# A change to a kernel

A Trainium2 kernel in Tile. Each change is traced through the code before it is run; then its result is given, and at the end why.

## The inputs

From the reference program:

~~~python
D_MODEL = 2048
BATCH = 1
SEQ = 256
DEPTH = 1
HEAD_DIM = 64
N_MIXERS = 4
HEADS_PER_MIXER = 8
GROUP_WIDTH = HEADS_PER_MIXER * HEAD_DIM
MIX_WIDTH = N_MIXERS * GROUP_WIDTH
N_HEADS_TOTAL = N_MIXERS * HEADS_PER_MIXER
SCALE = HEAD_DIM ** -0.5
REL_BUCKETS = 32
REL_MAX_DIST = 2048
DILATED_CONFIGS = ((128, 1), (512, 4), (2048, 16))
SWA_WINDOW = 128
SWA_KV_HEADS = 2
MOBA_BLOCK = 256
MOBA_TOPK = 3
NSA_KV_HEADS = 2
NSA_CMP_BLOCK = 32
NSA_CMP_STRIDE = 16
NSA_CMP_HIDDEN = 128
NSA_SLC_BLOCK = 64
NSA_SLC_TOPN = 16
NSA_WINDOW = 512
BAND_BLOCK = 128
QUERY_CHUNK = 64
N_EXPERTS = 16
N_EXPERT_GROUPS = 4
TOPK_GROUPS = 1
TOPK_EXPERTS = 2
D_EXPERT = 512
NORM_EPS = 1e-6
NEG_INF = -1e30
KV_B = SWA_KV_HEADS * HEAD_DIM
KV_D = NSA_KV_HEADS * HEAD_DIM
IN_COLS = sum(IN_SIZES)
kernel_name = "hybrid_parallel_heads_moe"
_drawn_inputs = setup_inputs
def setup_inputs(seed: int = 0) -> dict:
    key = jax.random.key(seed)
    ks = jax.random.split(key, 24)
    f32 = jnp.float32
    def nrm(k, shape, sc):
        return jax.random.normal(k, shape, f32) * sc
    D, E, F = D_MODEL, N_EXPERTS, D_EXPERT
    cin = NSA_CMP_BLOCK * HEAD_DIM
    return {
        "x": nrm(ks[0], (BATCH, SEQ, D), 1.0),
        "c": nrm(ks[1], (BATCH, D), 1.0),
        "rel_bias": nrm(ks[2], (REL_BUCKETS, N_HEADS_TOTAL), 0.5),
        "router_w": nrm(ks[3], (D, E), D ** -0.5),
        "router_bias": nrm(ks[4], (E,), 0.01),
        "norm1_g": 1.0 + nrm(ks[5], (DEPTH, D), 0.02),
        "norm2_g": 1.0 + nrm(ks[6], (DEPTH, D), 0.02),
        "ada_w": nrm(ks[7], (DEPTH, D, 6 * D), 0.3 * D ** -0.5),
        "ada_b": nrm(ks[8], (DEPTH, 6 * D), 0.02),
        "w_in": nrm(ks[9], (DEPTH, D, IN_COLS), D ** -0.5),
        "nsa_pe_k": nrm(ks[10], (DEPTH, NSA_CMP_BLOCK, HEAD_DIM), 0.5),
        "nsa_pe_v": nrm(ks[11], (DEPTH, NSA_CMP_BLOCK, HEAD_DIM), 0.5),
        "nsa_cmp_w1_k": nrm(ks[12], (DEPTH, cin, NSA_CMP_HIDDEN), cin ** -0.5),
        "nsa_cmp_w2_k": nrm(ks[13], (DEPTH, NSA_CMP_HIDDEN, HEAD_DIM), NSA_CMP_HIDDEN ** -0.5),
        "nsa_cmp_w1_v": nrm(ks[14], (DEPTH, cin, NSA_CMP_HIDDEN), cin ** -0.5),
        "nsa_cmp_w2_v": nrm(ks[15], (DEPTH, NSA_CMP_HIDDEN, HEAD_DIM), NSA_CMP_HIDDEN ** -0.5),
        "sinks": nrm(ks[16], (DEPTH, HEADS_PER_MIXER), 0.5),
        "mix_norm_g": 1.0 + nrm(ks[17], (DEPTH, N_MIXERS, GROUP_WIDTH), 0.02),
        "w_out": nrm(ks[18], (DEPTH, MIX_WIDTH, D), MIX_WIDTH ** -0.5),
        "exp_w_gate": nrm(ks[19], (DEPTH, E, D, F), D ** -0.5),
        "exp_w_up": nrm(ks[20], (DEPTH, E, D, F), D ** -0.5),
        "exp_w_down": nrm(ks[21], (DEPTH, E, F, D), F ** -0.5),
        "final_g": 1.0 + nrm(ks[22], (D,), 0.02),
    }
def setup_inputs(seed=0):
    import zlib
    import numpy as np
    out = dict(_drawn_inputs(seed))
    spreads = {}
    factors = {'norm1_g': 8.0,
     'norm2_g': 5.009,
     'nsa_pe_k': 5.829,
     'nsa_cmp_w2_k': 2.691,
     'sinks': 35.458,
     'mix_norm_g': 8.0,
     'final_g': 8.109}
    for name, (base, spread) in spreads.items():
        noise = np.random.default_rng([zlib.crc32(name.encode()), seed]).standard_normal(out[name].shape)
        drawn = base * np.exp(spread * noise) if base else spread * noise
        out[name] = __import__('jax').numpy.asarray(drawn.astype(out[name].dtype))
    for name, factor in factors.items():
        out[name] = (out[name] * factor).astype(out[name].dtype)
    return out
~~~

## The kernel

This version passes the check below. Parts that the changes do not touch are left out, as marked.

~~~python
import math
from contextlib import ExitStack
import ml_dtypes
import numpy as np
import concourse.bass as bass
import concourse.tile as tile
from concourse import mybir
from concourse._compat import with_exitstack
F32 = mybir.dt.float32
F32R = mybir.dt.float32r
BF = mybir.dt.bfloat16
I32 = mybir.dt.int32
AF = mybir.ActivationFunctionType
OP = mybir.AluOpType
AX = mybir.AxisListType
PSUM = bass.MemoryType.PSUM
D = 2048
S = 256
KC = D // 128
NE = 16
NP = NE // 2
F = 512
CAP = 64
VEC = {(n, b) for n in ("sc2", "g2") for b in range(4)}
TAIL = [("g2", b) for b in range(4)]
NEG = -1e30
EPS = 1e-6
TINY = float(np.finfo(np.float32).tiny)
MIX = {"A": 0, "B": 1, "C": 2, "D": 3}
# ... lines 30 to 36 stand in the diff
    dist = np.maximum(d, 0)
    with np.errstate(divide="ignore"):
        large = 16 + (np.log(np.maximum(dist, 1).astype(np.float32) / np.float32(16))
                      / np.float32(math.log(2048 / 16)) * np.float32(16)).astype(np.int32)
    bucket = np.where(dist < 16, dist, np.minimum(large, 31))
    onehot = ((np.arange(32)[:, None] == bucket[None, :]) & (d >= 0)[None, :]).astype(np.float32)
    count = ((d >= 0) & (d <= 128)).astype(int) + ((d >= 0) & (d % 4 == 0) & (d <= 512)) \
        + ((d >= 0) & (d % 16 == 0) & (d <= 2048))
    rows = [count == 0, (d < 0) | (d > 127), d < 0] + [count == 2] * 3 + [count == 3] * 3
    line = np.concatenate([onehot] * 3 + [np.stack(rows).astype(np.float32)]).astype(bf)
    extra = np.zeros((9, 32), np.float32)
    extra[0, 0:8] = NEG
    extra[1, 8:16] = NEG
# ... lines 50 to 58 left out
    ident = np.eye(128, dtype=np.float32)
# ... lines 60 to 69 left out
    iota = np.broadcast_to(np.arange(64, dtype=np.float32), (128, 64))
    consts = np.concatenate(
        [ident, upper, selm, sel24, ok.reshape(128, 32), cadd.reshape(128, 32), iota], axis=1)
    return {"k_line": line, "k_extra": extra, "k_const": np.ascontiguousarray(consts.astype(np.float32))}
class Slot:
    def __init__(self, pool, tag, parts, bufs):
        self.pool, self.tag, self.parts, self.bufs = pool, tag, parts, bufs
        self.given = self.done = 0
    def take(self, name):
        if self.given == 0:
            self.tile = self.pool.tile([128, UNIT * self.parts], F32, name=name, tag=self.tag, bufs=self.bufs)
        part = self.tile[:, UNIT * self.given:UNIT * self.given + UNIT]
        self.given += 1
        return part
class Stream:
    def __init__(self, nc, units, limit):
        self.nc, self.units, self.pos, self.limit = nc, units, 0, limit
        self.free, self.live = [], {}
    def add_slots(self, pool, names, parts=1, bufs=None):
        self.free += [s for n in names for s in [Slot(pool, n, parts, bufs)] for _ in range(parts)]
        self.pump()
    def pump(self):
        while self.free and self.pos < len(self.units):
            key, load = self.units[self.pos]
            if self.pos == self.limit:
                self.free = [s for s in self.free if s.parts == 1]
                self.limit = -1
                continue
            if key is None:
                load()
                self.pos += 1
                continue
            slot = self.free.pop(0)
            t = slot.take("u" + "".join(c for c in str(key) if c.isalnum()))
# ... lines 104 to 109 stand in the diff
        slot = self.live.pop(key)[1]
        slot.done += 1
        if slot.done == slot.parts:
            slot.given = slot.done = 0
            if slot.parts == 1 or self.limit >= 0:
                self.free += [slot] * slot.parts
        self.pump()
@with_exitstack
def hybrid_trunk_kernel(
    ctx: ExitStack, tc: tile.TileContext,
    x, ada_w, ada_b, w_in, w1k, w1v, w_out, exp_w_gate, exp_w_up, exp_w_down, final_g,
    pack_rows, pack_rows2, pack_cols, k_line, k_extra, k_const, out,
):
    nc = tc.nc
    V, A, P, G = nc.vector, nc.scalar, nc.tensor, nc.gpsimd
    mm = nc.tensor.matmul
# ... lines 126 to 130 left out
    def ada_units(col, key, n, kn):
        def mk(u):
            return lambda t: nc.sync.dma_start(
                t.rearrange("p (k n) -> p k n", k=kn), adaT[:, kn * u:kn * u + kn, col:col + n])
        return [((key, u), mk(u)) for u in range(KC // kn)]
    wtiles = [("D", "q", 0, 3840), ("D", "q", 1, 4096), ("D", "kdc", 0, 4352), ("D", "ks", 0, 4608),
              ("D", "kw", 0, 4864), ("D", "g", 0, 5120)]
# ... lines 138 to 141 left out
    def win_units(i):
        m, kind, j, col = wtiles[i]
        if kind == "g":
            return [((("w", i), 0), lambda t: nc.sync.dma_start(
                t[:, 0:384].rearrange("p (k n) -> p k n", k=KC), winT[:, :, col:col + 24]))]
        def mk(u):
            return lambda t: nc.sync.dma_start(
                t.rearrange("p (k n) -> p k n", k=4), winT[:, 4 * u:4 * u + 4, col:col + 256])
# ... lines 150 to 157 left out
    def pair_units(p):
# ... lines 159 to 164 left out
        return [((("gu", p), k, g), mkg(k, g)) for k in range(KC) for g in range(2)] \
            + [((("dn", p, n), f), mkd(n, f)) for n in range(4) for f in range(4)]
# ... lines 167 to 179 left out
    units = []
    for j in range(8):
        units += ada_tile(("sc1", j))
        if j == 0:
            units += [(None, lambda t=t: nc.sync.dma_start(xt[:, t, :], x[0, 128 * t:128 * t + 128, :])) for t in range(2)]
        units += [early_unit(2 * j)] + ada_tile(("sh1", j)) + [early_unit(2 * j + 1)]
        if NEARLY > 4 and j % 2:
            units.append(win_units(4)[j // 2])
    nphase0 = len(units)
# ... lines 189 to 198 left out
    for n, key in enumerate(wkeys):
        if n in (0, 2):
            order += [("w1", "kv"[n // 2], u) for u in range(2)]
        order.append(("w",) + key)
        while fi < len(akeys) and fi * (len(wkeys) - 1) < (n + 1) * len(akeys):
            order.append(("a",) + akeys[fi])
            fi += 1
    order += [("a",) + k for k in akeys[fi:]]
    for it in order:
        if it[0] == "w":
            units.append(win_units(it[1][1])[it[2]])
        elif it[0] == "w1":
            units.append(w1_units(it[1], {"k": w1k, "v": w1v}[it[1]])[it[2]])
        else:
            units.append(ada_block(it[1])[it[2]])
    order2, fi = [], 0
    akeys2 = [(k, u) for k in tail for u in range(8)]
    for i in range(32):
        order2.append(("o", i // 8, i % 8))
        while fi < len(akeys2) and fi * 31 < (i + 1) * len(akeys2):
            order2.append(("a",) + akeys2[fi])
            fi += 1
    order2 += [("a",) + k for k in akeys2[fi:]]
    for it in order2:
        units.append(wout_units(it[1])[it[2]] if it[0] == "o" else ada_block(it[1])[it[2]])
    for p in range(NP):
        units += pair_units(p)
    stream = Stream(nc, units, nphase0)
    const = ctx.enter_context(tc.tile_pool(name="const", bufs=1, side="left"))
    psum = ctx.enter_context(tc.tile_pool(name="psum", bufs=1, space=PSUM))
    ring1 = ctx.enter_context(tc.tile_pool(name="ring1", bufs=1, side="left", reuse_waits="tile"))
    attn_ctx = ctx.enter_context(ExitStack())
    attp = attn_ctx.enter_context(tc.tile_pool(name="attp", bufs=1, side="left", reuse_waits="tile"))
    h_ctx = ctx.enter_context(ExitStack())
    hp = h_ctx.enter_context(tc.tile_pool(name="hp", bufs=1, side="right", reuse_waits="tile"))
    def ps(tag, shape, name=None, dt=F32):
        return psum.tile(shape, dt, name=name or tag, tag=tag, bufs={"mm": 2, "S": 2, "PT": 2}.get(tag, 1))
    xt = const.tile([128, 2, D], F32, name="xt")
    rows = attp.tile([128, 128], F32, name="rows", tag="sq", bufs=2)
    nc.sync.dma_start(rows, pack_rows)
    ident = const.tile([128, 128], F32, name="ident")
    nc.sync.dma_start(ident, k_const[:, 0:128])
    kc = const.tile([128, 408], F32, name="kc")
# ... lines 242 to 246 left out
    pkc = const.tile([128, 280], F32, name="pkc")
# ... lines 248 to 251 left out
    A.dma_start(tabs[96:105, :], k_extra)
    stream.add_slots(ring1, [f"r{i}" for i in range(RING)])
    stream.add_slots(attp, ["qk", "qk"], 2, 2)
    ident = ident[:]
    upper, selm, sel24 = kc[:, 0:128], kc[:, 128:256], kc[:, 256:280]
    cok = kc[:, 280:312].rearrange("p (t n) -> p t n", t=2)
    cadd = kc[:, 312:344].rearrange("p (t n) -> p t n", t=2)
    iota = kc[:, 344:408]
    w2s = {"k": pk[:, 0:64], "v": pk[:, 64:128]}
    tab3 = pk[0:96, 128:160]
    rows2 = pk2[:]
    sink, rbias = pkc[:, 0:8], pkc[:, 8:24]
# ... lines 264 to 270 stand in the diff
        s = small([128, n], f"rs_s{n}")
        A.activation(s, v, AF.Sqrt)
        if not newton:
            V.reciprocal(dst, s)
            return
        r = small([128, n], f"rs_r{n}")
        V.reciprocal(r, s)
        t = small([128, n], f"rs_t{n}")
        V.tensor_tensor(t, r, r, OP.mult)
        V.tensor_tensor(t, t, v, OP.mult)
        V.tensor_scalar(t, t, -0.5, 1.5, OP.mult, OP.add)
        V.tensor_tensor(dst, r, t, OP.mult)
    rT = const.tile([128, 128], F32, name="rT")
    pt = ps("ada", [128, 128])
    P.transpose(pt, rows[:], ident)
    V.tensor_copy(rT, pt)
    cT = const.tile([128, 16], F32, name="cT")
    A.activation(cT, pt[:, 0:16], AF.Silu)
    abT, g1n = rT[:, 16:112], rT[:, 112:128]
    cB = const.tile([128, 16, 32], F32, name="cB")
    V.tensor_copy(cB, cT[:].unsqueeze(2).broadcast_to([128, 16, 32]))
    for o in (16, 64):
        V.tensor_scalar(abT[:, o:o + 16], abT[:, o:o + 16], 1.0, None, OP.add)
    gT = const.tile([128, 64], F32, name="gT")
    pt = ps("ada", [128, 64])
    P.transpose(pt, rows2, ident[0:64, 0:64])
# ... lines 297 to 301 left out
    r1 = attp.tile([96, 32], F32, name="tr1")
    V.tensor_copy(t1, tab3)
    V.tensor_tensor(r1, tab3, t1[:], OP.subtract)
    V.tensor_copy(t2, r1)
    V.tensor_tensor(r1, r1[:], t2[:], OP.subtract)
# ... lines 307 to 309 left out
    ssx = const.tile([128, 8], F32, name="ssx")
    vx = const.tile([128, 2], F32, name="vx")
    rx = const.tile([128, 2], F32, name="rx")
    rxb = attp.tile([128, 256], F32, name="rxb", tag="rb", bufs=1)
    xT = attp.tile([128, KC, 256], F32, name="xT", tag="oT")
    def norm1():
        for t in range(2):
            for q in range(4):
                junk = ps("S", [128, 512], name="junk")
                A.activation(junk, xt[:, t, 512 * q:512 * q + 512], AF.Square, accum_out=ssx[:, 4 * t + q:4 * t + q + 1])
        V.tensor_reduce(vx, ssx[:].rearrange("p (t q) -> p t q", t=2), AX.X, OP.add)
        V.tensor_scalar(vx, vx, 1.0 / D, EPS, OP.mult, OP.add)
        rsqrt(rx, vx[:], 2)
        pt = ps("pv", [128, 256])
        for t in range(2):
            dg = small([128, 128], "dg", bufs=2)
            V.tensor_scalar(dg, ident, rx[:, t:t + 1], None, OP.mult)
            mm(pt[:, 128 * t:128 * t + 128], ones[:], dg[:], start=True, stop=True)
        V.tensor_copy(rxb, pt)
    def ada_acc(key, us, acc, kn, width):
        if acc is None:
            acc = ps("ada", [128, width])
        for u in us:
            w = stream.get((key, u)).rearrange("p (k n) -> p k n", k=kn)
# ... lines 334 to 338 left out
        for u in us:
            stream.done((key, u))
# ... lines 341 to 343 left out
        A.copy(ev[:, 0:width], acc)
        return ev
    def ada_acc_v(key, u, acc):
        if acc is None:
            acc = small([128, 512], "ada_ev")
        w = stream.get((key, u)).rearrange("p (k n) -> p k n", k=2)
        for kk in range(2):
# ... lines 351 to 353 left out
            else:
                V.scalar_tensor_tensor(acc, w[:, kk, :], cT[:, k:k + 1], acc[:], OP.mult, OP.add)
        stream.done((key, u))
        return acc
    def ada_cols(ev, n, dst, off, gain=None, one=None, tag="PT"):
# ... lines 359 to 361 left out
        V.tensor_tensor(dst, pc[:], abT[:, off:off + n], OP.add)
        if gain is not None:
            V.tensor_tensor(dst, dst, gain, OP.mult)
    def spread(cols, dst):
        pr = ps("ada", [128, 4, 128], name="ada_r")
        for i in range(4):
            dg = small([128, 128], "dg", bufs=2)
            V.tensor_scalar(dg, ident, cols[:, i:i + 1], None, OP.mult)
            mm(pr[:, i, :], ones[:], dg[:], start=True, stop=True)
        A.copy(dst, pr[:].rearrange("p i n -> p (i n)"))
    A1 = const.tile([128, KC], F32, name="A1")
    B1 = const.tile([128, KC], F32, name="B1")
    A2 = const.tile([128, KC], F32, name="A2")
    B2 = const.tile([128, KC], F32, name="B2")
    g1c = const.tile([128, KC], F32, name="g1c")
    g2c = const.tile([128, KC], F32, name="g2c")
# ... lines 378 to 380 left out
    def bias_tiles(i):
        pb = ps("S", [128, 16, 32])
# ... lines 383 to 386 left out
        (A.copy if i % 2 else V.tensor_copy)(o, pb[:])
# ... lines 388 to 397 left out
    G.memset(zero, 0.0)
# ... lines 399 to 402 left out
    def halves(w, tag="whi", tag2="wlo", pool=None):
        hi = (pool or hp).tile([128, 1024], F32R, name="whi", tag=tag, bufs=2)
        A.copy(hi, w)
        lo = (pool or hp).tile([128, 1024], F32R, name="wlo", tag=tag2, bufs=2)
        V.tensor_tensor(lo, w, hi[:].bitcast(F32), OP.subtract)
        return hi[:], lo[:]
    early = [bank(tag) for tag in ("mm", "mm", "PT", "PT", "S")[:NEARLY]]
    esp = {}
    def early_split(k):
        esp[k] = halves(stream.get(("we", k)))
        stream.done(("we", k))
    def early_mms(k):
        hi, lo = esp.pop(k)
# ... lines 416 to 420 left out
    def early_split5(u):
        esp["5", u] = halves(stream.get((("w", 4), u)), "v", "v", attp)
        stream.done((("w", 4), u))
    def early_mms5(u):
        hi, lo = [a.rearrange("p (k n) -> p k n", k=4) for a in esp.pop(("5", u))]
# ... lines 426 to 430 left out
    def x_transposes(k):
        pt = ps("S", [128, 2, 256], name="xtr")
        for i in range(2):
            for t in range(2):
                P.transpose(pt[:, i, 128 * t:128 * t + 128], xt[:, t, 128 * (k + i):128 * (k + i) + 128], ident)
        V.tensor_tensor(xT[:, k:k + 2, :], pt[:], rxb[:].unsqueeze(1).broadcast_to([128, 2, 256]), OP.mult)
    def hidden(j):
        for k in (2 * j, 2 * j + 1):
            hs = attp.tile([128, 256], F32, name="hs", tag="hs", bufs=2)
            V.tensor_scalar(hs, xT[:, k, :], A1[:, k:k + 1], B1[:, k:k + 1], OP.mult, OP.add)
            A.copy(Hh[:, k, :], hs[:])
            V.tensor_tensor(Hl[:, k, :], hs[:], Hh[:, k, :].bitcast(F32), OP.subtract)
# ... lines 443 to 482 left out
    for i, (m, kind, j, col) in enumerate(wtiles):
        if i < NEARLY:
            continue
        if kind == "g":
            pieces.append((i, 0))
# ... lines 488 to 490 left out
    def split(n):
        key = (("w", pieces[n][0]), pieces[n][1])
        if wtiles[key[0][1]][1] != "g":
            split_out[n] = halves(stream.get(key))
            stream.done(key)
    acc_banks = {}
    def piece_mms(n):
        i, u = pieces[n]
        m, kind, j, col = wtiles[i]
        if kind == "g":
            w = stream.get((("w", i), 0))[:, 0:384].rearrange("p (k n) -> p k n", k=KC)
            o = ps("mm", [128, 256], name="gacc")
# ... lines 503 to 507 left out
            stream.done((("w", i), 0))
            gs = attp.tile([128, 256], F32, name="gs", tag="rb", bufs=1)
            G.memset(gs, 0.0)
# ... lines 511 to 517 left out
            qkv["D"]["g"] = gt
            return
        hv, lv = [a.rearrange("p (k n) -> p k n", k=4) for a in split_out.pop(n)]
        if u == 0:
            acc_banks[i] = bank("mm")
        for cc in range(2):
            o = acc_banks[i][:, cc, :]
            for kk in range(4):
                k = 4 * u + kk
                last = k == KC - 1 and cc == 1
                if kind == "v":
                    ts = slice(128 * cc, 128 * cc + 128)
# ... lines 530 to 536 left out
    def transposed_v(vT, dst):
        pv = ps("PT", [128, 2, 128], name="vtr")
        for t in range(2):
            P.transpose(pv[:, t, :], vT[:, 128 * t:128 * t + 128], ident)
        V.tensor_copy(dst, pv[:])
    def evac(i):
        m, kind, j, col = wtiles[i]
        b = acc_banks.pop(i) if i >= NEARLY else early[i]
        b = [b[:, cc, :] for cc in range(2)]
        q = qkv[m]
        if kind == "q":
            if j == 0:
                q["q"] = new(m, "q", [128, 4, 256])
            A.mul(q["q"][:, 2 * j, :], b[0], 0.125)
            A.mul(q["q"][:, 2 * j + 1, :], b[1], 0.125)
        elif kind == "k":
            if j == 0:
                q["k"] = new(m, "k", [128, 4, 256])
            A.copy(q["k"][:, 2 * j, :], b[0])
            A.copy(q["k"][:, 2 * j + 1, :], b[1])
        elif kind == "v":
            if j == 0:
                q["v"] = new(m, "v", [128, 2, 512])
            A.copy(q["v"][:, 0, 256 * j:256 * j + 256], b[0])
            A.copy(q["v"][:, 1, 256 * j:256 * j + 256], b[1])
        elif kind == "kdc":
            for nm, bb in (("k", b[0]), ("v", b[1])):
                q["c" + nm] = attp.tile([128, 256], F32, name="dc" + nm, tag="dc" + nm)
                (A.copy if nm == "k" else V.tensor_copy)(q["c" + nm], bb)
        else:
# ... lines 567 to 570 left out
            for v in range(2):
                for o in range(2):
                    (A.copy if o == v else V.tensor_copy)(
# ... lines 574 to 578 left out
    def compress():
        q = qkv["D"]
        for nm in "kv":
# ... lines 582 to 584 left out
            for g in range(2):
                for par in range(2):
                    mm(z[64 * par:64 * par + 64, g, :], ident[:, 64 * g:64 * g + 64], src[:, par, :],
                       start=True, stop=True)
            for g in range(2):
                zv = z[:, g, :].rearrange("p (m b) -> p b m", b=8)
                for a in range(2):
                    V.tensor_tensor(blk[:, 8 * a:8 * a + 8, g, :], zv[:, :, a:a + 15],
                                    peT[nm][:, 8 * a:8 * a + 8].unsqueeze(2).broadcast_to([128, 8, 15]), OP.add)
            yield
            hid = ps("pv", [128, 30], name="hid")
            for u in range(2):
                w1 = stream.get(("w1" + nm, u)).rearrange("p (c h) -> p c h", c=8)
# ... lines 598 to 600 left out
                stream.done(("w1" + nm, u))
# ... lines 602 to 604 left out
            if nm == "k":
# ... lines 606 to 609 left out
                G.memset(q["kc"], 0.0)
                for o in range(2):
                    V.tensor_copy(q["kc"][64 * o:64 * o + 64, :, o, :], kp[64 * o:64 * o + 64])
            else:
# ... lines 614 to 619 left out
                G.memset(vc, 0.0)
# ... lines 621 to 624 left out
    def cmp_probs():
        q = qkv["D"]
        sc = ps("S", [128, 2, 4, 32], name="scmp")
# ... lines 628 to 633 left out
        G.memset(pc, 0.0)
        pv = pc[:, :, :, 0:15]
        bc = lambda ap: ap[:, :, 0:15].unsqueeze(2).broadcast_to([128, 2, 8, 15])
        for t in range(2):
            V.tensor_tensor(pv[:, t].rearrange("p (m v) n -> p m v n", v=2),
                            sc[:, t, :, 0:30].rearrange("p m (v n) -> p m v n", v=2),
                            cadd[:, t:t + 1, 0:15].unsqueeze(1).broadcast_to([128, 4, 2, 15]), OP.add)
        st = attp.tile([128, 2, 8], F32, name="cst")
        V.tensor_reduce(st, pv, AX.X, OP.max)
        for t in range(2):
            V.tensor_tensor(pv[:, t], pv[:, t], st[:, t].unsqueeze(2).broadcast_to([128, 8, 15]), OP.subtract)
        yield
        for t in range(2):
            A.activation(pv[:, t], pv[:, t], AF.Exp)
            V.tensor_tensor(pv[:, t], pv[:, t], cok[:, t:t + 1, 0:15].broadcast_to([128, 8, 15]), OP.mult)
        V.tensor_reduce(st, pv, AX.X, OP.add)
        V.tensor_scalar(st, st, TINY, None, OP.max)
        V.reciprocal(st, st)
        V.tensor_tensor(st, st, q["g"][:, :, :, 0], OP.mult)
        for t in range(2):
            V.tensor_tensor(pv[:, t], pv[:, t], st[:, t].unsqueeze(2).broadcast_to([128, 8, 15]), OP.mult)
# ... lines 655 to 657 left out
        for g in range(2):
            for t in range(2):
                P.transpose(pp[:, g, 128 * t:128 * t + 128],
                            pc[:, t, 4 * g:4 * g + 4, :].rearrange("p h n -> p (h n)"), ident)
# ... lines 662 to 664 left out
    def attention(m):
# ... lines 666 to 668 left out
        if m == "D":
            yield from comp
            yield from cmp_probs()
        items = [(t, var) for t in range(4) for var in ((1, 2) if m == "D" else (0,))]
# ... lines 673 to 685 left out
        def scores(n):
            t, var = items[n]
            for v in range(2):
                sp = ps("S", [128, 384])
# ... lines 690 to 697 left out
                V.tensor_tensor_reduce(out=pr[:, 0:128], in0=sp[:, 0:128], in1=Th[:, 128:256], scale=1.0, scalar=-3e38,
                                       op0=OP.add, op1=OP.max, accum_out=mx[:, 0:1])
                V.tensor_tensor_reduce(out=pr[:, 128:384], in0=sp[:, 128:384], in1=Th, scale=1.0, scalar=-3e38,
                                       op0=OP.add, op1=OP.max, accum_out=mx[:, 1:2])
# ... lines 702 to 713 left out
        def normalise(n):
            t, var = items[n]
            for v in range(2):
                pr, den, es = probs[n, v]
                if es is not None:
                    V.tensor_tensor(den, den[:], es[:], OP.add)
                V.reciprocal(den, den)
                if m == "D":
# ... lines 722 to 724 left out
        def transp(n):
            for v in range(2):
                pr = probs.pop((n, v))[0]
                pp = ps("PT", [128, 384])
                for b in range(3):
                    P.transpose(pp[:, 128 * b:128 * b + 128], pr[:, 128 * b:128 * b + 128], ident)
                sb = attp.tile([128, 384], F32, name="probT", tag="probT", bufs=4)
                A.copy(sb, pp[:])
                PTs[n, v] = sb
        def values(n):
# ... lines 735 to 741 left out
            pT = [PTs.pop((n, v)) for v in range(2)]
            for v in range(2):
                if m == "D" and first:
                    h = head(t, v)
                    mm(oh[v], q["vc"][:, h // 4, h % 4, :], q["pcT"][:, h // 4, :], start=True, stop=False)
            for v in range(2):
                mm(oh[v], vtile(t, var, v, 0), pT[v][:, 0:256], start=first and m != "D", stop=False)
            for v in range(2):
                mm(oh[v][:, 128:256], vtile(t, var, v, 1), pT[v][:, 256:384], start=False, stop=last)
            if last:
                o = opv.pop(t)
                s = attp.tile([128, 256], F32, name="sq", tag="sq", bufs=2)
                A.activation(s, o[:], AF.Square)
                A.copy(oT[:, 4 * mi + t, :], o[:])
                sq[t] = s
        ssum = attp.tile([128, 256], F32, name="ssum", tag="dck", bufs=1)
        def sums(t):
            if t == 1:
                V.tensor_tensor(ssum, sq[0][:], sq[1][:], OP.add)
            elif t > 1:
                V.tensor_tensor(ssum, ssum[:], sq[t][:], OP.add)
# ... lines 763 to 777 left out
        mm(pb[:], ones[:], ssum[:], start=True, stop=True)
        V.tensor_scalar(ssum, pb[:], 1.0 / 512, EPS, OP.mult, OP.add)
# ... lines 780 to 791 left out
    def step(r):
        credit[0] += r
        while credit[0] >= 1:
            credit[0] -= 1
            while side and next(side[0], "end") == "end":
                side.pop(0)
    acc_of = {}
    def ada_finish(key, ev, one):
        nm, b = key
        d = slice(4 * b, 4 * b + 4)
        if nm == "sc2":
            ada_cols(ev, 4, A2[:, d], 64 + 4 * b, g2n[:, d], one=one and ones[:, 0:1])
        elif nm == "sh2":
            ada_cols(ev, 4, B2[:, d], 48 + 4 * b, one=one and ones[:, 0:1])
        else:
            ada_cols(ev, 4, (g1c if nm == "g1" else g2c)[:, d], (32 if nm == "g1" else 80) + 4 * b, one=one and ones[:, 0:1])
    late_cols = []
    def ada_item(key, u):
# ... lines 810 to 814 left out
        if u == 7:
            late_cols.append(lambda: ada_finish(key, acc_of.pop(key), vec or None))
# ... lines 817 to 821 left out
    for it in order:
        if it[0] == "w":
            i, u = pieces[pn]
            m = wtiles[i][0]
            for n in (pn, pn + 1):
                if n < len(pieces) and n not in split_out and (("w", pieces[n][0]), pieces[n][1]) in stream.live:
                    split(n)
            while late_cols:
                late_cols.pop(0)()
# ... lines 831 to 833 left out
            step({"D": 0, "C": 1.5, "A": 0.8, "B": 1.3}[m])
            if pn == len(pieces) or wtiles[pieces[pn][0]][0] != m:
                side.append(attention(m))
        elif it[0] == "a":
            ada_item(it[1], it[2])
    while late_cols:
        late_cols.pop(0)()
    h_ctx.close()
    op_ctx = ctx.enter_context(ExitStack())
    ohl = op_ctx.enter_context(tc.tile_pool(name="ohl", bufs=1, side="right", reuse_waits="tile"))
    Oh = ohl.tile([128, KC, 256], F32R, name="Oh")
    Ol = ohl.tile([128, KC, 256], F32R, name="Ol")
    def osplit(m):
        for t in range(4):
            ci = 4 * MIX[m] + t
            A.copy(Oh[:, ci, :], oT[:, ci, :])
            V.tensor_tensor(Ol[:, ci, :], oT[:, ci, :], Oh[:, ci, :].bitcast(F32), OP.subtract)
    while len(side) > 1:
        step(1)
# ... lines 853 to 867 stand in the diff
        G.memset(wr32, 0.0)
        V.tensor_tensor(wr32[:, :, 0:16], wr, A2[:].unsqueeze(2).broadcast_to([128, KC, 16]), OP.mult)
        wb = op.tile([128, KC, 16], F32, name="wb")
        V.tensor_tensor(wb, wr, B2[:].unsqueeze(2).broadcast_to([128, KC, 16]), OP.mult)
        wbs = op.tile([128, 16], F32, name="wbs")
        V.tensor_reduce(wbs, wb[:].rearrange("p k e -> p e k"), AX.X, OP.add)
        rt = ps("pv", [128, 256], name="rt")
    def router_part(n):
        for kk in range(0, 4, 2):
            px = ps("PT", [128, 2, 256])
            for i in range(2):
                k = 4 * n + kk + i
                for t in range(2):
                    P.transpose(px[:, i, 128 * t:128 * t + 128], xt[:, t, 128 * k:128 * k + 128], ident)
            xs = op.tile([128, 2, 256], F32, name="x1T", tag="x1T", bufs=2)
            A.copy(xs, px[:])
            for i in range(2):
                k = 4 * n + kk + i
                j = k % 4
                mm(rt[32 * j:32 * j + 32, :], wr32[:, k, :], xs[:, i, :], start=k < 4, stop=k >= 12,
# ... lines 888 to 892 left out
    for it in order2:
# ... lines 894 to 898 left out
        while late_cols:
            late_cols.pop(0)()
        if i == 6:
            attention_done()
        for ii in (i, i + 1):
            if ii < len(opieces) and ii not in osp and (("o", opieces[ii][0]), opieces[ii][1]) in stream.live:
                key = (("o", opieces[ii][0]), opieces[ii][1])
                osp[ii] = halves(stream.get(key), "whi2", "wlo2", ohl)
                stream.done(key)
        if u == 0:
            banks[n] = [ps("S" if n % 2 else "mm", [128, 512], name="oacc") for _ in range(2)]
        hi, lo = [a.rearrange("p (k n) -> p k n", k=2) for a in osp[i]]
        for kk in range(2):
            ci = 4 * MIX["DCAB"[u // 2]] + 2 * (u % 2) + kk
            for t in range(2):
                three(banks[n][t][:], hi[:, kk, :], lo[:, kk, :], Oh[:, ci, 128 * t:128 * t + 128],
                      Ol[:, ci, 128 * t:128 * t + 128], u == 0 and kk == 0, u == 7 and kk == 1, False)
# ... lines 916 to 923 stand in the diff
                V.tensor_tensor(xt[:, t, cs], xt[:, t, cs], tm[:], OP.add)
                jk = ps("ada", [128, 512], name="jk")
# ... lines 926 to 931 stand in the diff
    v1 = const.tile([128, 2], F32, name="v1")
    V.tensor_reduce(v1, ss1[:], AX.X, OP.add)
    V.tensor_scalar(v1, v1, 1.0 / D, EPS, OP.mult, OP.add)
    rs1 = const.tile([128, 2], F32, name="rs1")
    rsqrt(rs1, v1[:], 2)
    rts = op.tile([128, 256], F32, name="rts")
    V.tensor_copy(rts, rt[:])
    bb = ps("ada", [128, 16], name="bb")
    mm(bb[:], ones[:], wbs[:], start=True, stop=True)
    bsb = op.tile([128, 16], F32, name="bsb")
    V.tensor_copy(bsb, bb[:])
    lg = ps("ada", [128, 2, 16], name="lg")
# ... lines 944 to 949 left out
    for t in range(2):
        V.scalar_tensor_tensor(logit[:, t], lg[:, t], rs1[:, t:t + 1], bsb[:], OP.mult, OP.add)
# ... lines 952 to 954 left out
    V.tensor_tensor(score, aff[:], rbias.unsqueeze(1).broadcast_to(z3), OP.add)
    s4 = score[:].rearrange("p t (g i) -> p t g i", g=4)
    pr6 = rt_("pr6", [128, 2, 4, 6])
    for t in range(2):
        V.tensor_tensor(pr6[:, t, :, 0:3], s4[:, t, :, 0:3], s4[:, t, :, 1:4], OP.add)
        V.tensor_tensor(pr6[:, t, :, 3:5], s4[:, t, :, 0:2], s4[:, t, :, 2:4], OP.add)
        V.tensor_tensor(pr6[:, t, :, 5:6], s4[:, t, :, 0:1], s4[:, t, :, 3:4], OP.add)
    gs4 = rt_("gs4", [128, 2, 4])
    V.tensor_reduce(gs4, pr6[:], AX.X, OP.max)
    def first_max(vals, n, tag):
# ... lines 965 to 967 left out
        V.tensor_tensor(key, vals, mxv[:].unsqueeze(2).broadcast_to([128, 2, n]), OP.is_ge)
        V.scalar_tensor_tensor(key, key[:], -100.0, iota[:, 0:n].unsqueeze(1).broadcast_to([128, 2, n]), OP.mult, OP.add)
        V.tensor_reduce(mxv, key[:], AX.X, OP.min)
        V.tensor_tensor(key, key[:], mxv[:].unsqueeze(2).broadcast_to([128, 2, n]), OP.is_equal)
# ... lines 972 to 974 left out
    V.tensor_scalar(gneg, gsel[:], 1e30, -1e30, OP.mult, OP.add)
    msc = rt_("msc")
    for t in range(2):
        V.tensor_tensor(msc[:, t].rearrange("p (g i) -> p g i", g=4), s4[:, t],
                        gneg[:, t].unsqueeze(2).broadcast_to([128, 4, 4]), OP.add)
    oh1 = first_max(msc[:], 16, "a")
    V.scalar_tensor_tensor(msc, oh1[:], -3e30, msc[:], OP.mult, OP.add)
    oh2 = first_max(msc[:], 16, "b")
    sel = rt_("sel")
    V.tensor_tensor(sel, oh1[:], oh2[:], OP.add)
# ... lines 985 to 987 left out
    V.tensor_reduce(cs_, comb[:], AX.X, OP.add)
    V.reciprocal(cs_, cs_)
    comb2 = const.tile([128, 2, 16], F32, name="comb2")
    V.tensor_tensor(comb2, comb[:], cs_[:].unsqueeze(2).broadcast_to(z3), OP.mult)
    rk = ps("ada", [128, 3, 16], name="rk")
    mm(rk[:, 0, :], upper, sel[:, 0, :], start=True, stop=True)
    mm(rk[:, 1, :], ones[:], sel[:, 0, :], start=True, stop=False)
    mm(rk[:, 1, :], upper, sel[:, 1, :], start=False, stop=True)
    posm = const.tile([128, 2, 16], F32, name="posm")
    V.tensor_scalar(posm, rk[:, 0:2], 1.0, None, OP.add)
    V.tensor_tensor(posm, posm[:], sel[:], OP.mult)
    V.tensor_scalar(posm, posm[:], -1.0, None, OP.add)
    for t in range(2):
        mm(rk[:, 2, :], ones[:], sel[:, t, :], start=t == 0, stop=t == 1)
    most = const.tile([128, 1], F32, name="most")
    V.tensor_reduce(most, rk[:, 2, :], AX.X, OP.max)
    full = const.tile([128, 1], I32, name="full")
    V.tensor_scalar(full, most, float(CAP), None, OP.is_gt)
# ... lines 1006 to 1013 stand in the diff
        V.tensor_tensor(rest, rest[:], comb2[:], OP.mult)
        some = nc.values_load(full[0:1, 0:1], min_val=0, max_val=1)
        with tc.If(some > 0):
            with tc.For_i(0, NE, 1) as e:
                one = bass.ds(e, 1)
                for t in range(2):
                    col = small([128, 1], "wcol")
                    V.tensor_copy(col, rest[:, t, one])
                    dg = small([128, 128], "dg", bufs=2)
                    V.tensor_scalar(dg, ident, rs1[:, t:t + 1], None, OP.mult)
                    hT = ep.tile([128, KC, 128], F32, name="hTo", tag="xg", bufs=1)
                    for k0 in range(0, KC, 4):
                        pg = ps("pv", [128, 4, 128], name="pgo")
                        for i in range(4):
                            mm(pg[:, i, :], xt[:, t, 128 * (k0 + i):128 * (k0 + i) + 128], dg[:], start=True, stop=True)
                        for i in range(4):
                            k = k0 + i
                            A.activation(hT[:, k, :], pg[:, i, :], AF.Identity, bias=B2[:, k:k + 1], scale=A2[:, k:k + 1])
# ... lines 1032 to 1043 stand in the diff
                        P.transpose(hpT[:, f, :], he[:, 128 * f:128 * f + 128], ident)
                    heT = ep.tile([128, 4, 128], F32, name="heTo", tag="heT", bufs=1)
                    V.tensor_copy(heT, hpT[:])
                    for n in range(4):
# ... lines 1048 to 1058 stand in the diff
        oh = ep.tile([128, 2, 2, CAP], F32, name="oh", tag="oh", bufs=2)
        for t in range(2):
            V.tensor_tensor(oh[:, t], iota.unsqueeze(1).broadcast_to([128, 2, CAP]),
                            posm[:, t, 2 * p:2 * p + 2].unsqueeze(2).broadcast_to([128, 2, CAP]), OP.is_equal)
        ohs = ep.tile([128, 2, 2 * CAP], F32, name="ohs", tag="ohs", bufs=2)
        for t in range(2):
            V.tensor_scalar(ohs[:, t], oh[:, t].rearrange("p e s -> p (e s)"), rs1[:, t:t + 1], None, OP.mult)
        sp = ps("ada", [128, 256], name="sp")
        for t in range(2):
            P.transpose(sp[:, 128 * t:128 * t + 128], oh[:, t].rearrange("p e s -> p (e s)"), ident)
        M = ep.tile([128, 256], F32R, name="M", tag="M", bufs=2)
        V.tensor_copy(M, sp[:])
        wp = ps("ada", [128, 2], name="wp")
        for t in range(2):
            mm(wp[:], oh[:, t].rearrange("p e s -> p (e s)"), comb2[:, t, 2 * p:2 * p + 2], start=t == 0, stop=t == 1)
        wsl = ep.tile([128, 1], F32, name="wsl", tag="wsl", bufs=2)
        for e in range(2):
            V.tensor_copy(wsl[64 * e:64 * e + 64], wp[64 * e:64 * e + 64, e:e + 1])
        st[p] = dict(ohs=ohs, M=M, w=wsl)
    def gather(p):
        ohs = st[p]["ohs"]
        xg = ep.tile([128, KC, 128], F32, name="xg", tag="xg", bufs=1)
        for k0 in range(0, KC, 4):
            pg = ps("pv" if k0 % 8 else "ada", [128, 4, 128], name="pg")
            for i in range(4):
                k = k0 + i
                for t in range(2):
                    mm(pg[:, i, :], xt[:, t, 128 * k:128 * k + 128], ohs[:, t, :], start=t == 0, stop=t == 1)
            for i in range(4):
                k = k0 + i
                if i % 2:
                    A.activation(xg[:, k, :], pg[:, i, :], AF.Identity, bias=B2[:, k:k + 1], scale=A2[:, k:k + 1])
                else:
                    V.tensor_scalar(xg[:, k, :], pg[:, i, :], A2[:, k:k + 1], B2[:, k:k + 1], OP.mult, OP.add)
            yield
        st[p]["xg"] = xg
    slots(0)
    overflow()
    run(gather(0))
    ssy = const.tile([128, 2, 4], F32, name="ssy")
    for p in range(NP):
        xg = st[p]["xg"]
# ... lines 1101 to 1106 stand in the diff
                for e in range(2):
                    mm(o[64 * e:64 * e + 64, :], xg[:, k, 64 * e:64 * e + 64], w[:, e, :],
                       start=k == 0, stop=k == KC - 1)
                stream.done(key)
        sg = ep.tile([128, F], F32, name="sg", tag="sg", bufs=1)
# ... lines 1112 to 1120 stand in the diff
        hpT = ps("ada", [128, 4, 128], name="hpT")
        for f in range(4):
            P.transpose(hpT[:, f, :], he[:, 128 * f:128 * f + 128], ident)
        heT = ep.tile([128, 4, 128], F32, name="heT", tag="heT", bufs=1)
        V.tensor_copy(heT, hpT[:])
        def scatter(n, yh, yl):
            for t in range(2):
                o = ps("PT", [128, 512], name="sco")
                ts = slice(128 * t, 128 * t + 128)
                mm(o[:], st[p]["M"][:, ts], yh[:], start=True, stop=False)
                mm(o[:], st[p]["M"][:, ts], yl[:], start=False, stop=True)
                cs = slice(512 * n, 512 * n + 512)
                V.tensor_tensor(y[:, t, cs], y[:, t, cs], o[:], OP.add)
# ... lines 1134 to 1139 stand in the diff
            for f in range(4):
                key = (("dn", p, n), f)
                w = stream.get(key).rearrange("p (e n) -> p e n", e=2)
                for e in range(2):
                    mm(dn[64 * e:64 * e + 64, :], heT[:, f, 64 * e:64 * e + 64], w[:, e, :],
                       start=f == 0, stop=f == 3)
                stream.done(key)
# ... lines 1147 to 1176 stand in the diff
    got = {n: np.ascontiguousarray(inputs[n]) for n in _INS}
    flat = lambda n: np.asarray(inputs[n]).reshape(-1, 128)
    got["pack_rows"] = np.concatenate([flat("c"), flat("ada_b"), flat("norm1_g")])
    got["pack_rows2"] = np.concatenate([flat("norm2_g"), flat("mix_norm_g"), flat("nsa_pe_k"), flat("nsa_pe_v")])
    tab3 = np.zeros((128, 32), np.float32)
    tab3[:96] = np.tile(np.asarray(inputs["rel_bias"]), (3, 1))
    wr = np.asarray(inputs["router_w"]).reshape(KC, 128, NE).transpose(1, 0, 2).reshape(128, KC * NE)
    got["pack_cols"] = np.ascontiguousarray(np.concatenate(
        [np.asarray(inputs["nsa_cmp_w2_k"])[0], np.asarray(inputs["nsa_cmp_w2_v"])[0], tab3,
         np.broadcast_to(np.asarray(inputs["sinks"])[0], (128, 8)),
         np.broadcast_to(np.asarray(inputs["router_bias"]), (128, NE)), wr], axis=1))
    got.update(shape_constants())
    return got
def kernel(**inputs):
# ... lines 1191 to 1194 left out
    for name, a in arrays_of(inputs).items():
        arrays[f"in_{name}_dram"] = a
        args.append(nc.dram_tensor(f"in_{name}_dram", a.shape, mybir.dt.from_np(a.dtype), kind="ExternalInput").ap())
    args.append(nc.dram_tensor("out_0_dram", (1, S, D), F32, kind="ExternalOutput").ap())
# ... lines 1199 to 1202 left out
~~~

## The check

Each version is built for the chip and then run in the instruction-level simulator with its race detector on. The run must end, and the outputs must be finite and agree with the reference within bounds. A version can fail by a data race, a semaphore race, a deadlock, NaN or inf, wrong values, a read of memory that it has not written, or a refusal by the build. The simulator fills memory that was never written with NaN and refuses most reads of bytes that still belong to an earlier tile. Tile gives a tile its slot at its first write; tiles of one tag take their slots in the order in which the code first writes them, while other ready work may be reordered; a deadlock over slots is found when the kernel is built.

## Change 1, to the kernel above

~~~diff
--- before.py
+++ after.py
@@ -30,7 +30,8 @@
 UNIT = 1024
 NEARLY = 5
 RING = 7
-LATE = 19
+LATE = 20
+EXTRA = 5
 def shape_constants():
     bf = ml_dtypes.bfloat16
     d = np.arange(383) - 127
@@ -104,6 +105,9 @@
             load(t)
             self.live[key] = (t, slot)
             self.pos += 1
+    def spare(self, name):
+        assert self.pos == len(self.units)
+        return self.free.pop(0).take(name)
     def get(self, key):
         return self.live[key][0]
     def done(self, key):
@@ -264,7 +268,8 @@
     wr = pkc[:, 24:280].rearrange("p (k e) -> p k e", k=KC)
     ones = const.tile([128, 128], F32, name="ones")
     V.memset(ones, 1.0)
-    ones1 = ones[0:1, :]
+    fg4 = const.tile([4, 512], F32, name="fg4")
+    A.dma_start(fg4, final_g.rearrange("(q n) -> q n", q=4))
     def small(shape, name, dt=F32, bufs=2):
         return const.tile(shape, dt, name=name, tag=name, bufs=bufs)
     def rsqrt(dst, v, n, newton=True):
@@ -853,15 +858,14 @@
     for m in "DCA":
         osplit(m)
     ss1 = const.tile([128, 2, 4], F32, name="ss1")
-    late = op = wr32 = wbs = rt = g2b = None
+    late = op = wr32 = wbs = rt = None
     def attention_done():
-        nonlocal late, op, wr32, wbs, rt, g2b
+        nonlocal late, op, wr32, wbs, rt
         while side:
             step(1)
         osplit("B")
         attn_ctx.close()
         late = ctx.enter_context(tc.tile_pool(name="late", bufs=1, side="left", reuse_waits="tile"))
-        g2b = late.tile([128, D], F32, name="g2b")
         stream.add_slots(late, [f"s{i}" for i in range(LATE)])
         op = op_ctx.enter_context(tc.tile_pool(name="op", bufs=1, side="right", reuse_waits="tile"))
         wr32 = op.tile([128, KC, 32], F32, name="wr32")
@@ -916,8 +920,6 @@
         step(2)
         if u == 7:
             cs = slice(512 * n, 512 * n + 512)
-            g1b = op.tile([128, 512], F32, name="g1b", tag="g1b", bufs=2)
-            spread(g1c[:, 4 * n:4 * n + 4], g1b[:])
             for t in range(2):
                 tm = op.tile([128, 512], F32, name="tm", tag="tm", bufs=2)
                 V.tensor_tensor(tm, banks[n][t][:], g1b[:], OP.mult)
@@ -926,6 +928,9 @@
                 A.activation(jk, xt[:, t, cs], AF.Square, accum_out=ss1[:, t, n:n + 1])
         if u == 1 and n:
             router_part(n - 1)
+        if u == 6:
+            g1b = op.tile([128, 512], F32, name="g1b", tag="g1b", bufs=2)
+            spread(g1c[:, 4 * n:4 * n + 4], g1b[:])
     router_part(3)
     while late_cols:
         late_cols.pop(0)()
@@ -1006,8 +1011,8 @@
     op_ctx.close()
     ep = ctx.enter_context(tc.tile_pool(name="ep", bufs=1, side="right", reuse_waits="tile"))
     y = ep.tile([128, 2, D], F32, name="y")
-    for t in range(2):
-        G.tensor_copy(y[:, t, :], xt[:, t, :])
+    G.memset(y, 0.0)
+    stream.add_slots(ep, [f"e{i}" for i in range(EXTRA)])
     def overflow():
         rest = const.tile([128, 2, 16], F32, name="rest")
         V.tensor_scalar(rest, posm[:], float(CAP), None, OP.is_ge)
@@ -1032,12 +1037,12 @@
                     acc = [ps("mm", [128, 512], name="acco") for _ in range(2)]
                     for k in range(KC):
                         for w_, o in ((exp_w_gate, acc[0]), (exp_w_up, acc[1])):
-                            w = ep.tile([128, 512], F32, name="wo", tag="yo", bufs=2)
+                            w = ep.tile([128, 512], F32, name="wo", tag="yh", bufs=2)
                             nc.sync.dma_start(w[:].unsqueeze(1), w_[0, one, 128 * k:128 * k + 128, :].rearrange("e p f -> p e f"))
                             mm(o[:], hT[:, k, :], w[:], start=k == 0, stop=k == KC - 1)
                     sg = ep.tile([128, F], F32, name="sgo", tag="sg", bufs=1)
                     A.activation(sg, acc[0][:], AF.Silu)
-                    he = ep.tile([128, F], F32, name="heo", tag="yl", bufs=2)
+                    he = ep.tile([128, F], F32, name="heo", tag="he", bufs=1)
                     V.tensor_tensor(he, acc[1][:], sg[:], OP.mult)
                     hpT = ps("ada", [128, 4, 128], name="hpTo")
                     for f in range(4):
@@ -1048,11 +1053,11 @@
                         cs = slice(512 * n, 512 * n + 512)
                         dn = ps("S", [128, 512], name="dno")
                         for f in range(4):
-                            w = ep.tile([128, 512], F32, name="wo", tag="yo", bufs=2)
+                            w = ep.tile([128, 512], F32, name="wo", tag="yh", bufs=2)
                             nc.sync.dma_start(w[:].unsqueeze(1), exp_w_down[0, one, 128 * f:128 * f + 128, cs].rearrange("e p f -> p e f"))
                             mm(dn[:], heT[:, f, :], w[:], start=f == 0, stop=f == 3)
-                        yo = ep.tile([128, 512], F32, name="yoo", tag="yh", bufs=2)
-                        V.scalar_tensor_tensor(yo, dn[:], col[:, 0:1], g2b[:, cs], OP.mult, OP.mult)
+                        yo = ep.tile([128, 512], F32, name="yoo", tag="yl", bufs=2)
+                        V.tensor_scalar(yo, dn[:], col[:, 0:1], None, OP.mult)
                         V.tensor_tensor(y[:, t, cs], y[:, t, cs], yo[:], OP.add)
     st = {}
     def slots(p):
@@ -1101,6 +1106,23 @@
         gp = ps("mm", [128, 512], name="gatep")
         up = ps("mm", [128, 512], name="upp")
         for k in range(KC):
+            if p == NP - 1 and k == 12:
+                g2r, fgr = [], []
+                for h in range(2):
+                    g2r.append(stream.spare(f"g2r{h}"))
+                    for b in range(2):
+                        spread(g2c[:, 8 * h + 4 * b:8 * h + 4 * b + 4], g2r[h][:, 512 * b:512 * b + 512])
+                    for t in range(2):
+                        cs = slice(1024 * h, 1024 * h + 1024)
+                        V.tensor_tensor(y[:, t, cs], y[:, t, cs], g2r[h], OP.mult)
+                        V.tensor_tensor(y[:, t, cs], y[:, t, cs], xt[:, t, cs], OP.add)
+                for h in range(2):
+                    fgr.append(stream.spare(f"fgr{h}"))
+                    for b in range(2):
+                        pf = ps("ada", [128, 512], name="pf")
+                        q = 2 * h + b
+                        mm(pf[:], ident[0:4, q:q + 1].broadcast_to([4, 128]), fg4[:], start=True, stop=True)
+                        A.copy(fgr[h][:, 512 * b:512 * b + 512], pf[:])
             for g, o in ((0, gp), (1, up)):
                 key = (("gu", p), k, g)
                 w = stream.get(key).rearrange("p (e f) -> p e f", e=2)
@@ -1112,9 +1134,6 @@
         A.activation(sg, gp[:], AF.Silu)
         he = ep.tile([128, F], F32, name="he", tag="he", bufs=1)
         V.tensor_tensor(he, up[:], sg[:], OP.mult)
-        if p == 0:
-            for b in range(4):
-                spread(g2c[:, 4 * b:4 * b + 4], g2b[:, 512 * b:512 * b + 512])
         if p + 1 < NP:
             slots(p + 1)
             run(gather(p + 1))
@@ -1134,6 +1153,7 @@
                 if p == NP - 1:
                     jk = ep.tile([128, 512], F32, name="jk2", tag="sg", bufs=1)
                     A.activation(jk, y[:, t, cs], AF.Square, accum_out=ssy[:, t, n:n + 1])
+                    V.tensor_tensor(y[:, t, cs], y[:, t, cs], fgr[n // 2][:, 512 * (n % 2):512 * (n % 2) + 512], OP.mult)
         pend = None
         for n in range(4):
             dn = ps("S", [128, 512], name="dn")
@@ -1147,30 +1167,33 @@
             if pend:
                 scatter(*pend)
             cs = slice(512 * n, 512 * n + 512)
-            yo = ep.tile([128, 512], F32, name="yo", tag="yo", bufs=2)
-            V.scalar_tensor_tensor(yo, dn[:], st[p]["w"][:], g2b[:, cs], OP.mult, OP.mult)
             yh = ep.tile([128, 512], F32R, name="yh", tag="yh", bufs=2)
-            A.copy(yh, yo[:])
             yl = ep.tile([128, 512], F32R, name="yl", tag="yl", bufs=2)
-            V.tensor_tensor(yl, yo[:], yh[:].bitcast(F32), OP.subtract)
+            wsl = st[p]["w"][:]
+            if p < NP - 1:
+                A.mul(yh, dn[:], wsl)
+                V.scalar_tensor_tensor(yl, dn[:], wsl, yh[:].bitcast(F32), OP.mult, OP.subtract)
+            else:
+                yo = ep.tile([128, 512], F32, name="yo", tag="he", bufs=1)
+                V.scalar_tensor_tensor(yo, dn[:], wsl, g2r[n // 2][:, 512 * (n % 2):512 * (n % 2) + 512], OP.mult, OP.mult)
+                A.copy(yh, yo[:])
+                V.tensor_tensor(yl, yo[:], yh[:].bitcast(F32), OP.subtract)
             pend = (n, yh, yl)
         scatter(*pend)
         st.pop(p)
-    fgb = ep.tile([128, D], F32, name="fgb", tag="xg", bufs=1)
-    for q in range(4):
-        fgr = ep.tile([1, 512], F32, name="fgr", tag="fgr", bufs=1)
-        G.dma_start(fgr, final_g[512 * q:512 * q + 512].unsqueeze(0))
-        pf = ps("S", [128, 512], name="pf")
-        mm(pf[:], ones1, fgr[:], start=True, stop=True)
-        A.copy(fgb[:, 512 * q:512 * q + 512], pf[:])
     vy = const.tile([128, 2], F32, name="vy")
     V.tensor_reduce(vy, ssy[:], AX.X, OP.add)
     V.tensor_scalar(vy, vy, 1.0 / D, EPS, OP.mult, OP.add)
     ry = const.tile([128, 2], F32, name="ry")
     rsqrt(ry, vy[:], 2)
     for t in range(2):
-        V.scalar_tensor_tensor(y[:, t, :], y[:, t, :], ry[:, t:t + 1], fgb[:], OP.mult, OP.mult)
-        (A if t else nc.sync).dma_start(out[0, 128 * t:128 * t + 128, :], y[:, t, :])
+        for h in range(2):
+            cs = slice(1024 * h, 1024 * h + 1024)
+            if t:
+                A.mul(y[:, t, cs], y[:, t, cs], ry[:, t:t + 1])
+            else:
+                V.tensor_scalar(y[:, t, cs], y[:, t, cs], ry[:, t:t + 1], None, OP.mult)
+            (A if t else nc.sync).dma_start(out[0, 128 * t:128 * t + 128, cs], y[:, t, cs])
 _INS = ['x', 'ada_w', 'ada_b', 'w_in', 'nsa_cmp_w1_k', 'nsa_cmp_w1_v', 'w_out',
         'exp_w_gate', 'exp_w_up', 'exp_w_down', 'final_g']
 def arrays_of(inputs):
~~~

### Trace

1. The diff, hunk by hunk:
 - `LATE` 19→20, new `EXTRA = 5`: tags s0..s19 and e0..e4, 4 KiB each.
 - `Stream.spare`: asserts that the stream is exhausted, then takes a free slot.
 - `ones1` goes; `fg4` [4,512] F32 is loaded on the ACT queue from `final_g`.
 - `g2b` (8 KiB in `late`) goes.
 - `g1b` and its `spread` move from u==7 to the end of u==6.
 - `y` starts at 0 instead of `xt`; five slots of `ep` join the stream.
 - Overflow branch: `wo` to tag yh, `heo` to he, `yoo` to yl, without g2.
 - Last pair, k==12: g2 and final_g rows are spread into four spare slots; y is scaled by g2, then `xt` is added.
 - The p==0 spread goes; the last scatter multiplies y by `fgr`; `yh`/`yl` are formed from `dn` directly for p<7.
 - The tail multiplies by `ry` in halves and stores.

2. Does the assertion in `spare` hold at p=7, k=12? Single-part slots: RING 7 + LATE 20 + EXTRA 5 = 32. The two-part attention slots leave at `self.pos == self.limit`, where `free` keeps only `s.parts == 1`, and `done` returns them only while `limit >= 0`. The last pair has 16·2 = 32 gu units and 4·4 = 16 dn units, 48 in all. With 32 slots, `pos` reaches the end once 16 are done, after k=7. At k=12, 24 are done and 24 are live, leaving 8 free. `pos == len(self.units)` holds and four pops succeed. Later `done` calls only append to `free`, since `pump` has no unit left.

3. Can a spare tile be written while its slot still feeds a matmul? Its slot was freed after k=8 or k=9 in code order, and `take` asks for a fresh tile of the same tag with `given == 0`, because `done` reset it. Its first write, the `A.copy(dst, ...)` in `spread` or, for `fgr`, the `A.copy` from `pf`, waits for the earlier tile's readers, the matmuls of k=8 or 9. Those precede the spread's matmuls in code order and need nothing later. No cycle.

4. PSUM at k=12: `gp` and `up` hold the two mm buffers with groups open. `spread` and `pf` use tag ada, another bank, so their start flags clear bits elsewhere; the Trainium skill on PSUM limits the clearing to the output's own 2 KiB bank. Is a tile of ada held across this point? `slots` and `gather` of p=7 ran during p=6, their ada tiles already read; `hpT` comes after the loop. With one buffer, each `pr`/`pf` waits only for the preceding copy.

5. The `pf` matmul: `ident[0:4, q:q+1].broadcast_to([4, 128])` is a stationary operand of K=4, M=128, column step 0; moving is `fg4[:]`, K=4, N=512, one bank. Row q of `fg4` is selected: q=0 gives elements 0..511, q=3 gives 1536..2047. `fgr[h]` takes b=0,1 as q=2h+b, so h=1 holds 1024..2047. Both operands start at partition 0 and are F32. The Trainium skill's weight-load page gives a column step range that includes 0. `fg4` is fully written by its DMA, and Tile orders that before the read.

6. `g1b` moved: for n=0 it is made after the matmuls of u=6 and read at u=7 of the same n; for n=3 likewise. The name is a local of the kernel function, so it survives the iterations between. Is `g1c` written by then? The printed lines drain `late_cols` after the first `order`, while `TAIL` defers only g2; the construction of `akeys` is left out. The ada bank is shared with `jk`, which has finished its use per n. At two buffers of g1b, the n=2 write waits for the reads of n=0.

7. Values. Before: y = xt + Σ g2·(expert terms). Now y = Σ over overflow and pairs 0..6 without g2; at p=7, k=12 it is multiplied by g2, then xt is added. Is every scatter of p=6 ahead of that? `scatter(*pend)` closes p=6 before p=7 begins, and y's accesses are tracked. Pair 7 then contributes `yo` = dn·wsl·g2. Columns: n=0,1 read `g2r[0]`, n=2,3 `g2r[1]`; `g2c[:, 8h+4b: ...+4]` covers chunk 2h+b. The overflow `yoo` is added to y before the scaling, hence scaled once. `g2c` is complete, since `late_cols` is drained after `router_part(3)`.

8. The norm: in the last scatter, `jk` reads y for `ssy` before the new multiply by `fgr` in code order, so the ACT read precedes the VectorE write through a tracked dependency. Each column block gets its last addition immediately before. The tail multiplies by `ry`, giving y·final_g·ry. Correct.

9. The yh/yl pair: `A.mul(yh, dn[:], wsl)` writes F32R rounded from dn·wsl; `yl` = dn·wsl − yh on VectorE with one PSUM input and one SBUF input. The Trainium skill's PSUM page allows one PSUM tensor input, and a pointer scalar does not count. `A.mul` with a [128,1] pointer: the ACTIVATE scale may be a per-partition operand, as the skill's ScalarE page states. Whether the two roundings of the product match matters only at fp32's last bit. ACT and VectorE both read `dn`'s bank, but `yl` depends on `yh`, so they are ordered.

10. Tag he, one buffer: `he` of p=7 is last read by the transposes into `hpT`; `yo` for n=0 comes after. `yo` n+1 waits for `yl` n, which depends on nothing later. Overflow: `heo` is read by its transposes before the next iteration; `wo` rotates two yh buffers, each released by its matmul; `yoo` rotates in yl. No tile waits on a later one.

11. Space. The late phase loses 8 KiB and gains 4 on the left, and `fg4` adds 2. `ep`: y 16, xg 8, oh 2, ohs 2, M 2, sg 2, he 2, heT 2, yh 4, yl 4, e 20 = 64 KiB plus `wsl`. The right side it replaces held Oh and Ol 32, whi2/wlo2 16, wr32 2, wb 1, x1T 4, g1b 4, tm 4, rts 1 = 64 KiB plus small router tiles. So `ep` is about what already sat beside the same left side. In the attention phase `fg4` adds 2 KiB; that total cannot be formed because `attp` and `hp` lines are left out.

12. Early e-slot loads: the SP queue issues them after `op_ctx.close()`; their first writes wait for op/ohl readers, all earlier work. The removed `ones1` and `g2b` have no printed use left. `G.memset(y, 0.0)` covers y before any addition.

13. Weighing: the riskiest access is the spare tile written amid open gate and up groups. It closes through the count of 24 live among 32 slots and the separate ada bank. What remains is the unsummable space and the step-0 stationary operand, neither showing a fault. The forecast is a pass.

Verdict before the run: it passes the check (chance of passing: 83 in 100).

### Result

The version passed the check.

## Why change 1 passed

A near version deadlocked:

~~~text
DeadlockException: Deadlock detected!
Tile oh_7722 (needed by I-7723, InstTensorTensor from kernel.py::1066) is waiting for a slot of tag 'oh' (without tag= or offset=, a tile's tag is its name) of pool 'ep' (bufs=2); all of that tag's slots are held by oh_7068, oh_7395.
Tile wo_6495 (needed by I-6439, BassTileConditionalBlock from kernel.py::1021) is waiting for a slot of tag 'ohs' of pool 'ep' (bufs=2); only 1 of that tag's slots is held (by ohs_6408), but this control-flow block can't start until as many are free as its body uses.
[cut]
~~~

From that version to this one:

~~~diff
--- before.py
+++ after.py
@@ -1038,5 +1038,5 @@
                     for k in range(KC):
                         for w_, o in ((exp_w_gate, acc[0]), (exp_w_up, acc[1])):
-                            w = ep.tile([128, 512], F32, name="wo", tag="ohs", bufs=2)
+                            w = ep.tile([128, 512], F32, name="wo", tag="yh", bufs=2)
                             nc.sync.dma_start(w[:].unsqueeze(1), w_[0, one, 128 * k:128 * k + 128, :].rearrange("e p f -> p e f"))
                             mm(o[:], hT[:, k, :], w[:], start=k == 0, stop=k == KC - 1)
@@ -1054,5 +1054,5 @@
                         dn = ps("S", [128, 512], name="dno")
                         for f in range(4):
-                            w = ep.tile([128, 512], F32, name="wo", tag="ohs", bufs=2)
+                            w = ep.tile([128, 512], F32, name="wo", tag="yh", bufs=2)
                             nc.sync.dma_start(w[:].unsqueeze(1), exp_w_down[0, one, 128 * f:128 * f + 128, cs].rearrange("e p f -> p e f"))
                             mm(dn[:], heT[:, f, :], w[:], start=f == 0, stop=f == 3)
~~~

The change could most easily have broken in the overflow branch, where the weight tiles `wo` needed a new home once tag "yo" was dropped from it. The calls run `slots(0)`, `overflow()`, `run(gather(0))`. So when the `tc.If` block is reached, `slots(0)` has already written tile `ohs`, and `gather(0)`, its reader, comes after the block.

The near version put `wo` under tag "ohs". Its message states the rule: the block "can't start until as many are free as its body uses". One of the two slots was held by ohs_6408. Likely the cycle closes through tag "xg" (bufs=1): the body writes `hTo` there first, and `gather(0)`, which would release `ohs`, needs `xg` after it. The message is cut and does not print that link; the wait for `oh` is probably a consequence further along.

Here `wo` carries tag="yh", bufs=2. Pair 0 first writes `yh` after `overflow()`, so both slots are free when the block starts. The same holds for `yoo` under "yl" and `heo` under "he". In the earlier kernel tag "yo" gave the same protection, being first written in the block too. The spare slots also hold: 32 slots against 48 units in the last pair leave 8 free at k=12, and four are taken.

On a chip. No chip run of this version is shown, and a pass in the simulator leaves that open.

The trace in hindsight. The outcome was reached without the deciding point: step 10 checks "`wo` rotates two yh buffers, each released by its matmul" inside the branch only. It does not ask which slots of the tag are held when the block starts, though `slots(0)` stands before `overflow()`. Step 13 accordingly names the spare tile as the riskiest access. Steps 2 and 3 close that one correctly: 7 + 20 + 5 = 32 slots, 24 live at k=12, 8 free. Step 5's column step range is a fast-weight-load limit, which the Trainium skill's TensorE page excludes for FP32, so it did not settle the step-0 operand; the build and the simulator accepted it. Steps 6 and 11 rested partly on left-out lines; the pass settles the space for this build.

To carry over. When a tile inside a Tile control-flow block is moved to another tag, check which slots of that tag are already held when the block starts, and whether their last readers come only after the block.
